# A change to a kernel

A Trainium2 kernel in Tile for eight cores. Each change is traced through the code before it is run; then its result is given, and at the end why.

## The reference

~~~python
import math
import jax, jax.numpy as jnp
from jax import lax
import numpy as np
D_MODEL = 2048
BATCH = 1
SEQ = 256
DEPTH = 1
HEAD_DIM = 128
ATTN_WIDTH = D_MODEL // 2
N_ATTN_HEADS = ATTN_WIDTH // HEAD_DIM
CONV_WIDTH = D_MODEL - ATTN_WIDTH
CONV_K = 3
IN_WIDTH = 3 * ATTN_WIDTH + 3 * CONV_WIDTH
D_FF = ((8 * D_MODEL // 3 + 255) // 256) * 256
N_MOD = 9
Q_BLOCK = 128
FFN_RES = 0.5
EPS = 1e-6
kernel_name = "hymba_stickbreak_shortconv_macaron_adaln"
def rms_norm(h):
    hf = h.astype(jnp.float32)
    hf = hf * lax.rsqrt(jnp.mean(hf * hf, axis=-1, keepdims=True) + EPS)
    return hf.astype(h.dtype)
def rms_norm_gain(h, gain):
    return rms_norm(h) * gain
def modulate(h, shift, scale):
    return h * (1.0 + scale[:, None, :]) + shift[:, None, :]
def swiglu(h, w_gu, w_down):
    gate, up = jnp.split(h @ w_gu, 2, axis=-1)
    return (jax.nn.silu(gate) * up) @ w_down
def stick_breaking_attention(q, k, v):
    seq = q.shape[2]
    inv_sqrt_d = 1.0 / math.sqrt(q.shape[-1])
    qf = q.astype(jnp.float32)
    kf = k.astype(jnp.float32)
    outs = []
    for b in range(seq // Q_BLOCK):
        t0, t1 = b * Q_BLOCK, (b + 1) * Q_BLOCK
        z = jnp.einsum('bhtd,bhsd->bhts', qf[:, :, t0:t1], kf[:, :, :t1]) * inv_sqrt_d
        t_idx = t0 + jnp.arange(Q_BLOCK)[:, None]
        s_idx = jnp.arange(t1)[None, :]
        causal = s_idx < t_idx
        log_fail = jnp.where(causal, jax.nn.log_sigmoid(-z), 0.0)
        log_tail = lax.cumsum(log_fail, axis=3, reverse=True) - log_fail
        a = jnp.where(causal, jnp.exp(jax.nn.log_sigmoid(z) + log_tail), 0.0)
        outs.append(jnp.einsum('bhts,bhsd->bhtd', a.astype(v.dtype), v[:, :, :t1]))
    return jnp.concatenate(outs, axis=2)
def causal_short_conv(u, w):
    ch = u.shape[-1]
    return lax.conv_general_dilated(
        u, w[:, None, :], window_strides=(1,), padding=[(CONV_K - 1, 0)],
        dimension_numbers=('NWC', 'WIO', 'NWC'), feature_group_count=ch)
def hybrid_mixer(h, w_in, q_norm_w, k_norm_w, conv_w, w_out):
    bsz, seq, _ = h.shape
    proj = h @ w_in
    offs = np.cumsum([ATTN_WIDTH, ATTN_WIDTH, ATTN_WIDTH, CONV_WIDTH, CONV_WIDTH])
    q, k, v, gate_b, gate_c, u = jnp.split(proj, list(offs), axis=-1)
    def heads(t):
        return t.reshape(bsz, seq, N_ATTN_HEADS, HEAD_DIM)
    q = rms_norm_gain(heads(q), q_norm_w).transpose(0, 2, 1, 3)
    k = rms_norm_gain(heads(k), k_norm_w).transpose(0, 2, 1, 3)
    v = heads(v).transpose(0, 2, 1, 3)
    attn = stick_breaking_attention(q, k, v).transpose(0, 2, 1, 3).reshape(bsz, seq, ATTN_WIDTH)
    conv = gate_b * causal_short_conv(gate_c * u, conv_w)
    return jnp.concatenate([attn, conv], axis=-1) @ w_out
def setup_float32(seed: int = 0) -> dict:
    key = jax.random.key(0)
    ks = jax.random.split(key, 13)
    f32 = jnp.float32
    def nrm(k, shape, scale):
        return jax.random.normal(k, shape, f32) * scale
    return {
        "x": nrm(ks[0], (BATCH, SEQ, D_MODEL), 1.0),
        "c": nrm(ks[1], (BATCH, D_MODEL), 1.0),
        "w_ada": nrm(ks[2], (DEPTH, D_MODEL, N_MOD * D_MODEL), 0.5 * D_MODEL ** -0.5),
        "b_ada": nrm(ks[3], (DEPTH, N_MOD * D_MODEL), 0.02),
        "w1_gu": nrm(ks[4], (DEPTH, D_MODEL, 2 * D_FF), D_MODEL ** -0.5),
        "w1_down": nrm(ks[5], (DEPTH, D_FF, D_MODEL), D_FF ** -0.5),
        "w_in": nrm(ks[6], (DEPTH, D_MODEL, IN_WIDTH), D_MODEL ** -0.5),
        "q_norm_w": 1.0 + nrm(ks[7], (DEPTH, HEAD_DIM), 0.02),
        "k_norm_w": 1.0 + nrm(ks[8], (DEPTH, HEAD_DIM), 0.02),
        "conv_w": nrm(ks[9], (DEPTH, CONV_K, CONV_WIDTH), CONV_K ** -0.5),
        "w_out": nrm(ks[10], (DEPTH, D_MODEL, D_MODEL), D_MODEL ** -0.5),
        "w2_gu": nrm(ks[11], (DEPTH, D_MODEL, 2 * D_FF), D_MODEL ** -0.5),
        "w2_down": nrm(ks[12], (DEPTH, D_FF, D_MODEL), D_FF ** -0.5),
    }
def reference_float32(x, c, w_ada, b_ada, w1_gu, w1_down, w_in, q_norm_w, k_norm_w,
              conv_w, w_out, w2_gu, w2_down):
    c_act = jax.nn.silu(c)
    for l in range(DEPTH):
        mod = c_act @ w_ada[l] + b_ada[l]
        (sh1, sc1, g1, sh2, sc2, g2, sh3, sc3, g3) = jnp.split(mod, N_MOD, axis=-1)
        h = modulate(rms_norm(x), sh1, sc1)
        x = x + FFN_RES * g1[:, None, :] * swiglu(h, w1_gu[l], w1_down[l])
        h = modulate(rms_norm(x), sh2, sc2)
        x = x + g2[:, None, :] * hybrid_mixer(h, w_in[l], q_norm_w[l], k_norm_w[l], conv_w[l], w_out[l])
        h = modulate(rms_norm(x), sh3, sc3)
        x = x + FFN_RES * g3[:, None, :] * swiglu(h, w2_gu[l], w2_down[l])
    return x
_drawn_inputs = setup_float32
def setup_float32(seed=0):
    import zlib
    import numpy as np
    out = dict(_drawn_inputs(seed))
    spreads = {}
    factors = {'q_norm_w': 28.813, 'k_norm_w': 25.244}
    for name, (base, spread) in spreads.items():
        noise = np.random.default_rng([zlib.crc32(name.encode()), seed]).standard_normal(out[name].shape)
        drawn = base * np.exp(spread * noise) if base else spread * noise
        out[name] = __import__('jax').numpy.asarray(drawn.astype(out[name].dtype))
    for name, factor in factors.items():
        out[name] = (out[name] * factor).astype(out[name].dtype)
    return out
def setup_inputs():
    return {k: jnp.asarray(v).astype(jnp.bfloat16) for k, v in setup_float32(0).items()}
def reference(**inputs):
    out = reference_float32(**{k: v.astype(jnp.float32) for k, v in inputs.items()})
    return jax.tree.map(lambda v: v.astype(jnp.bfloat16), out)
~~~

## The kernel

This version passes the check below.

~~~python
from concourse import mybir, bass
BF = mybir.dt.bfloat16
F32 = mybir.dt.float32
ACT = mybir.ActivationFunctionType
ALU = mybir.AluOpType
ET = mybir.EngineType
EPS = 1e-6
D = 2048
FF = 704
QUEUE = 800000
def input_shard_spec():
    ax = ("core_a", "core_b", "hbm")
    return {"w1_down": (None, ax, None), "w2_down": (None, ax, None), "w_in": (None, None, "core_a")}
def kernel(tc, ins, outs):
    nc = tc.nc
    out = outs[0]
    pid = None
    issued = []
    def dma(out, in_):
        i = nc.sync.dma_start(out=out, in_=in_)
        size = max(out.nbytes(), 1 << 15)
        ahead = 0
        for j, n in reversed(issued):
            ahead += n
            if ahead > QUEUE:
                tc.add_manual_dep(i.ins, j.ins.name, mybir.DependencyInfo(mybir.DependencyClass.Sync, mybir.DependencyReason.DATA), reason="load queue")
                break
        issued.append((i, size))
        return i
    v, s, g, pe = nc.vector, nc.scalar, nc.gpsimd, nc.tensor
    with tc.sbuf_pool(name="sb", bufs=1) as sb, tc.psum_pool(name="pp", bufs=8) as pp:
        def ps(cols=512, dt=F32):
            return pp.tile([128, cols], dt, name="ps", tag="ps")
        def T(shape, dt, name, **kw):
            return sb.tile(shape, dt, name=name, **kw)
        r_ss = [T([128, 8, 2], F32, "r_ss0")] + [T([128, 8, 1], F32, f"r_ss{k}") for k in range(1, 5)]
        bufU = [T([128, 2048], BF, f"bufU{h}") for h in range(2)]
        bufP = [T([128, 2048], BF, f"bufP{h}") for h in range(2)]
        bufH = [T([128, 2064 - 16 * h], BF, f"bufH{h}") for h in range(2)]
        view = lambda b, f: b[:, 0:8 * f].rearrange("p (r f) -> p r f", r=8)
        r_h1 = [view(bufU[i], 256) for i in range(2)]
        r_fin = r_h1
        r_a1 = [view(bufP[h], 256) for h in range(2)]
        r_a2 = r_a1
        r_mx = r_a1
        r_h2 = [view(bufH[h], 258 - 2 * h) for h in range(2)]
        r_h3 = r_h2
        r_ss = [r[:] for r in r_ss]
        recvs = r_ss + [b[:] for b in bufU + bufP + bufH]
        w_gu = T([128, 16, 2, FF], BF, "w_gu")
        w_mx = T([128, 16, 128], BF, "w_mx")
        w_dn = T([128, 6, D], BF, "w_dn")
        w_in = T([128, 16, 768], BF, "w_in")
        w_out = T([128, 16, 256], BF, "w_out")
        ada = {}
        ORDER = [1, 0, 2, 4, 3, 5, 7, 6, 8]
        brow = T([128, 256], BF, "brow")
        xin = T([128, 2, 256], BF, "xin")
        cin = T([128, 16], BF, "cin")
        cw = T([128, 2, 3], BF, "cw")
        sel = T([128, 8], F32, "sel")
        isat = T([128, 1], F32, "isat")
        qkw = T([128, 2], BF, "qkw")
        def load_ada(k):
            m = ORDER[k]
            ada[k] = T([128, 16, 256], BF, f"ada{k}", tag=f"ada{k % 3}")
            for a in range(4):
                dma(out=ada[k][:, 4 * a:4 * a + 4, :], in_=ins["w_ada"][0].rearrange("(p k) n -> p k n", k=16)[:, 4 * a:4 * a + 4, bass.ds(pid * 256 + D * m, 256)])
        def load_gu(w):
            wv = w_gu[:].rearrange("p (r i) h f -> p i r h f", i=2)
            gv = w.rearrange("(r i p) n -> p i r n", p=128, i=2)
            for i in range(2):
                for q in range(4):
                    for hf in range(2):
                        if small:
                            small.pop(0)()
                        dma(out=wv[:, i, 2 * q:2 * q + 2, hf, :], in_=gv[:, i, 2 * q:2 * q + 2, bass.ds(pid * FF + 5632 * hf, FF)])
        def mix_gu():
            for q in range(2):
                for hf in range(2):
                    v.tensor_copy(w_mx[:, 8 * q:8 * q + 8, 64 * hf:64 * hf + 64], w_gu[:, 8 * q:8 * q + 8, hf, 640:704])
        def load_dn(w, c0=0):
            for c in range(c0, 5):
                for e in range(2):
                    dma(out=w_dn[:, c, 1024 * e:1024 * e + 1024], in_=w[128 * c:128 * c + 128, 1024 * e:1024 * e + 1024])
            dma(out=w_dn[64:128, 5, :], in_=w[640:704, :])
        def load_cw(a):
            dma(out=cw[:, a, :], in_=ins["conv_w"][0].rearrange("k n -> n k")[bass.ds((pid & 3) * 256 + 128 * a, 128), :])
        small = [
            lambda: None,
            lambda: None,
            lambda: None,
            lambda: None,
            lambda: load_cw(0),
            lambda: load_cw(1),
            lambda: dma(out=qkw[:, 0:1], in_=ins["q_norm_w"].rearrange("o n -> n o")),
            lambda: dma(out=qkw[:, 1:2], in_=ins["k_norm_w"].rearrange("o n -> n o")),
            lambda: dma(out=isat[:], in_=sel[:, bass.ds(pid, 1)]),
        ]
        v.memset(brow[:], 0.0)
        v.memset(sel[:, 0:4], 1.0)
        v.memset(sel[:, 4:8], 0.0)
        v.memset(w_dn[0:64, 5, :], 0.0)
        for e in range(2):
            dma(out=w_dn[:, 0, 1024 * e:1024 * e + 1024], in_=ins["w1_down"][0, 0:128, 1024 * e:1024 * e + 1024])
        dma(out=cin[:], in_=ins["c"][0].rearrange("(p k) -> p k", k=16))
        pid = nc.sync.partition_id()
        dma(out=xin[:], in_=ins["x"][0].rearrange("(h p) n -> p h n", p=128)[:, :, bass.ds(pid * 256, 256)])
        load_ada(0)
        dma(out=brow[0:9, :], in_=ins["b_ada"][0].rearrange("(m n) -> m n", m=9)[:, bass.ds(pid * 256, 256)])
        load_ada(1)
        load_gu(ins["w1_gu"][0])
        load_dn(ins["w1_down"][0], 1)
        load_ada(2)
        def load_in():
            inv = ins["w_in"][0].rearrange("(k p) n -> p k n", p=128)
            for ty in range(3):
                for a in range(4):
                    dma(out=w_in[:, 4 * a:4 * a + 4, 256 * ty:256 * ty + 256], in_=inv[:, 4 * a:4 * a + 4, bass.ds((pid & 3) * 256 + 1024 * ty, 256)])
        def load_out():
            for a in range(4):
                dma(out=w_out[:, 4 * a:4 * a + 4, :], in_=ins["w_out"][0].rearrange("(k p) n -> p k n", p=128)[:, 4 * a:4 * a + 4, bass.ds(pid * 256, 256)])
        ident = T([128, 128], BF, "ident")
        identF = T([128, 128], F32, "identF")
        oneD = T([128, 128], BF, "oneD")
        onesF = T([128, 128], F32, "onesF")
        ones1 = T([128, 1], BF, "ones1")
        nhalf = T([128, 4], F32, "nhalf")
        maskM = T([128, 128], BF, "maskM")
        zer = T([128, 257], F32, "zer")
        s.preload_act_table(ACT.Silu)
        g.memset(identF[:], 0.0)
        g.affine_select(out=identF[:], in_=identF[:], compare_op=ALU.not_equal, fill=1.0, base=0, pattern=[[-1, 128]], channel_multiplier=1)
        g.memset(maskM[:], 0.0)
        g.affine_select(out=maskM[:], in_=maskM[:], compare_op=ALU.is_gt, fill=-1e30, base=0, pattern=[[-1, 128]], channel_multiplier=1)
        v.tensor_copy(ident[:], identF[:])
        v.memset(onesF[:], 1.0)
        v.memset(ones1[:], 1.0)
        v.memset(oneD[:], 1.0 / 128)
        v.memset(nhalf[:], -0.5)
        v.memset(zer[:], 0.0)
        v.memset(zer[:, 0:1], 1.0)
        with tc.collective(replica_groups=[list(range(8))], shared_outs=recvs, sems=24) as cc:
            semi = [0]
            def bcast(dst, src, a2a=False):
                sem = cc.sems[semi[0]]
                semi[0] += 1
                kw = dict(rearrange="R p S f -> S p R f") if a2a else dict(repeat="R p f -> S p R f")
                n = cc.remote_dma_broadcast_einops(dst, src[:], remote_sem=sem, **kw)
                return lambda: cc.wait_inc(sem, n, acquire=[dst])
            with tc.manual_schedule(engines={ET.PE, ET.SP, ET.Activation, ET.DVE, ET.Pool}):
                body(nc, tc, ins, out, locals())
def body(nc, tc, ins, out, L):
    v, s, g, pe = nc.vector, nc.scalar, nc.gpsimd, nc.tensor
    T, ps, bcast = L["T"], L["ps"], L["bcast"]
    ident, identF, oneD, onesF, ones1, nhalf, maskM, zer = (L[k] for k in ("ident", "identF", "oneD", "onesF", "ones1", "nhalf", "maskM", "zer"))
    w_gu, w_mx, w_dn, w_in, w_out, ada, ORDER, brow = (L[k] for k in ("w_gu", "w_mx", "w_dn", "w_in", "w_out", "ada", "ORDER", "brow"))
    xin, cin, cw, qkw, isat = (L[k] for k in ("xin", "cin", "cw", "qkw", "isat"))
    r_ss, r_h1, r_a1, r_h2, r_mx, r_h3, r_a2, r_fin = (L[k] for k in ("r_ss", "r_h1", "r_a1", "r_h2", "r_mx", "r_h3", "r_a2", "r_fin"))
    mm = pe.matmul
    load_ada, load_in, load_out, load_gu, load_dn = (L[k] for k in ("load_ada", "load_in", "load_out", "load_gu", "load_dn"))
    mix_gu = L["mix_gu"]
    cact = T([128, 16], BF, "cact")
    s.activation(cact[:], cin[:], ACT.Silu)
    def warm(n):
        p = ps()
        for _ in range(n):
            mm(p[:], lhsT=oneD[:], rhs=oneD[:].unsqueeze(1).to_broadcast([128, 4, 128]), start=True, stop=True)
    mod = {}
    def mods(k):
        m = ORDER[k]
        p = ps(2)
        for i in range(2):
            for kk in range(16):
                mm(p[:, i:i + 1], lhsT=ada[k][:, kk, 128 * i:128 * i + 128], rhs=cact[:, kk:kk + 1], start=(kk == 0), stop=False)
            mm(p[:, i:i + 1], lhsT=brow[:, 128 * i:128 * i + 128], rhs=ident[:, m:m + 1], start=False, stop=True)
        t = T([128, 2], F32, f"mod{m}")
        if m in (1, 4, 7):
            v.tensor_scalar(t[:], p[:], 1.0, None, ALU.add)
        elif m in (2, 8):
            v.tensor_scalar(t[:], p[:], 0.5, None, ALU.mult)
        else:
            v.tensor_copy(t[:], p[:])
        mod[m] = t
    X0 = T([128, 2, 256], F32, "X0", tag="Xa")
    X1 = T([128, 2, 256], F32, "X1")
    pt = ps(512, BF)
    for i in range(2):
        for h in range(2):
            pe.transpose(pt[:, 256 * i + 128 * h:256 * i + 128 * h + 128], xin[:, h, 128 * i:128 * i + 128], ident[:])
    v.tensor_copy(X0[:].rearrange("p i t -> p (i t)"), pt[:])
    def ssq_sq(k, X, halves):
        t0, t1 = 128 * halves[0], 128 * halves[-1] + 128
        sq = T([128, 2, t1 - t0], BF, f"sq{k}", tag="sq", bufs=1)
        s.activation(sq[:], X[:, :, t0:t1], ACT.Square, scale=D ** -0.5)
        return sq
    def ssq_mm(k, sq):
        n = sq.shape[-1] // 128
        p = ps(2)
        for a in range(n):
            for i in range(2):
                mm(p[:, a:a + 1], lhsT=sq[:, i, 128 * a:128 * a + 128], rhs=ones1[:], start=(i == 0), stop=(i == 1))
        ss = T([128, n], F32, f"ss{k}")
        v.tensor_scalar(ss[:], p[:, 0:n], EPS / 8, None, ALU.add)
        return bcast(r_ss[k], ss)
    def norm_recv(k, wait, n):
        wait()
        ms = T([128, n], F32, f"ms{k}")
        v.tensor_reduce(ms[:], r_ss[k].rearrange("p r n -> p n r"), mybir.AxisListType.X, ALU.add)
        r = T([128, n], F32, f"r{k}")
        g.tensor_tensor(r[:], ms[:], nhalf[:, 0:n], ALU.pow)
        p = ps(256)
        for a in range(n):
            dg = T([128, 128], F32, f"dg{k}_{a}", tag=f"dg{a}")
            v.tensor_scalar(dg[:], identF[:], r[:, a:a + 1], None, ALU.mult)
            mm(p[:, 128 * a:128 * a + 128], lhsT=onesF[:], rhs=dg[:], start=True, stop=True)
        return p
    def norm_bc(k, wait):
        p = norm_recv(k, wait, 1)
        rs = T([128, 128], F32, f"rs{k}", tag=f"rs{(k - 1) % 2}")
        s.activation(rs[:], p[:, 0:128], ACT.Copy)
        return rs
    def h_send(k, h, X, sc, sh, dst):
        n = 129 - h
        hb = T([128, 2, n], BF, f"hb{k}")
        if h == 0:
            v.tensor_copy(hb[:, :, 128:129], sh[:].rearrange("p (i o) -> p i o", o=1))
        s.activation(hb[:, 0, 0:128], X[:, 0, 128 * h:128 * h + 128], ACT.Copy, scale=sc[:, 0:1])
        v.tensor_scalar(hb[:, 1, 0:128], X[:, 1, 128 * h:128 * h + 128], sc[:, 1:2], None, ALU.mult)
        return bcast(dst, hb[:].rearrange("p i t -> p (i t)"))
    def hk(buf, h, kc):
        n = 129 - h
        return buf[h][:, kc // 2, n * (kc % 2):n * (kc % 2) + n]
    w = ssq_mm(0, ssq_sq(0, X0, [0, 1]))
    mods(0)
    load_ada(3)
    R = norm_recv(0, w, 2)
    xr = T([128, 2, 256], F32, "xr", tag="P")
    for i in range(2):
        v.tensor_tensor(xr[:, i, :], X0[:, i, :], R[:], ALU.mult)
    mods(1)
    load_ada(4)
    load_in()
    hb1 = T([128, 2, 256], BF, "hb1")
    s.activation(hb1[:, 0, :], xr[:, 0, :], ACT.Identity, scale=mod[1][:, 0:1], bias=mod[0][:, 0:1])
    v.tensor_scalar(hb1[:, 1, :], xr[:, 1, :], mod[1][:, 1:2], mod[0][:, 1:2], ALU.mult, ALU.add)
    h1w = [bcast(r_h1[i], hb1[:, i, :]) for i in range(2)]
    pg = [ps() for _ in range(6)]
    warm(8)
    for i in range(2):
        h1w[i]()
        for r in range(8):
            kc = 2 * r + i
            rhs = r_h1[i][:, r, :]
            last = kc == 15
            for c in range(5):
                for hf in range(2):
                    mm(pg[c][:, 256 * hf:256 * hf + 256], lhsT=w_gu[:, kc, hf, 128 * c:128 * c + 128], rhs=rhs,
                       start=(kc == 0 and hf == 0), stop=last, skip_group_check=True)
    mix_gu()
    for kc in range(16):
        mm(pg[5][:, 0:256], lhsT=w_mx[:, kc, :], rhs=r_h1[kc % 2][:, kc // 2, :], start=(kc == 0), stop=(kc == 15))
    act = T([128, 6, 256], BF, "act")
    v.memset(act[0:64, 5, :], 0.0)
    def glu(gp, up, dst, lo=0, src_lo=None):
        n = dst.shape[-1]
        sg = T([128, 256], F32, "sg", tag="sg", bufs=2)
        s.activation(sg[lo:128, 0:n], gp, ACT.Silu)
        v.tensor_tensor(dst, sg[lo:128, 0:n], up, ALU.mult)
    for c in range(5):
        glu(pg[c][:, 0:256], pg[c][:, 256:512], act[:, c, :])
    glu(pg[5][0:64, 0:256], pg[5][64:128, 0:256], act[64:128, 5, :], lo=64)
    load_out()
    dsrc = [T([128, 8, 256], BF, f"dsrc{h}") for h in range(2)]
    def down_q(h, q):
        p = ps()
        for b in range(4):
            kc = 4 * q + b
            for c in range(6):
                mm(p[:, 128 * b:128 * b + 128], lhsT=w_dn[:, c, 128 * kc:128 * kc + 128], rhs=act[:, c, 128 * h:128 * h + 128], start=(c == 0), stop=(c == 5))
        o = dsrc[h][:, 2 * q:2 * q + 2, :].rearrange("p s f -> p (s f)")
        if q % 2:
            s.activation(o, p[:], ACT.Copy)
        else:
            v.tensor_copy(o, p[:])
    def sum8(recv, wait):
        wait()
        p = ps(256)
        for r in range(8):
            mm(p[:], lhsT=ident[:], rhs=recv[:, r, :], start=(r == 0), stop=(r == 7))
        return p
    def resid(X, p, gain, Xp, h):
        for i in range(2):
            v.scalar_tensor_tensor(X[:, i, 128 * h:128 * h + 128], p[:, 128 * i:128 * i + 128], gain[:, i:i + 1], Xp[:, i, 128 * h:128 * h + 128], ALU.mult, ALU.add)
    s.preload_act_table(ACT.Sigmoid)
    h2w, ssw = [None, None], [None, None]
    def mid(h, w):
        p = sum8(r_a1[h], w)
        resid(X1, p, mod[2], X0, h)
    def pay(h):
        h2w[h] = h_send(1 + h, h, X1, mod[4], mod[3], r_h2[h])
        st[h]["sq"] = ssq_sq(1 + h, X1, [h])
    def mid2(h):
        ssw[h] = ssq_mm(1 + h, st[h]["sq"])
    cvg = T([128, 1], F32, "cvg")
    g.tensor_scalar(cvg[:], isat[:], -1.0, 1.0, ALU.mult, ALU.add)
    cwf = T([128, 2, 3], F32, "cwf")
    g.tensor_scalar(cwf[:], cw[:], cvg[:], None, ALU.mult)
    qkf = T([128, 1], F32, "qkf")
    g.tensor_tensor(qkf[:], qkw[:, 0:1], qkw[:, 1:2], ALU.mult)
    g.tensor_scalar(qkf[:], qkf[:], 128 ** -0.5, -1.0, ALU.mult, ALU.add)
    g.tensor_scalar(qkf[:], qkf[:], isat[:], 1.0, ALU.mult, ALU.add)
    cu = T([128, 2, 258], BF, "cu")
    g.memset(cu[:, :, 0:2], 0.0)
    cdiag = T([128, 3, 2, 128], BF, "cdiag")
    for k in range(3):
        for a in range(2):
            v.tensor_scalar(cdiag[:, k, a, :], ident[:], cwf[:, a, k:k + 1], None, ALU.mult)
    kT = T([128, 2, 256], BF, "kT")
    vS = T([128, 2, 256], BF, "vS")
    p_ = T([128, 2, 258], F32, "p_")
    P = T([128, 2, 258], F32, "P")
    shw = T([128, 3, 2], F32, "shw")
    shq = T([128, 2], F32, "shq")
    st = [dict(), dict()]
    def proj(h, slot, blocks=(0, 1)):
        if slot == 0:
            h2w[h]()
        n = 129 - h
        if 0 in blocks:
            st[h][slot] = ps()
        p = st[h][slot]
        for a in blocks:
            for kc in range(16):
                mm(p[:, n * a:n * a + n], lhsT=w_in[:, kc, 256 * slot + 128 * a:256 * slot + 128 * a + 128], rhs=hk(r_h2, h, kc), start=(kc == 0), stop=(kc == 15))
    def ev(h, slot):
        d = st[h]
        n = 129 - h
        pv = d[slot][:, 0:2 * n].rearrange("p (a t) -> p a t", a=2)
        if h == 0:
            v.tensor_copy(shw[:, slot, :].rearrange("p (a o) -> p a o", o=1), pv[:, :, 128:129])
            if slot == 0:
                v.tensor_scalar(shq[:], shw[:, 0, :], qkf[:], None, ALU.mult)
        t = T([128, 2, 128], F32, f"t{h}{slot}", tag=f"t{slot}")
        v.tensor_tensor(t[:], pv[:, :, 0:128], d["R"][:].unsqueeze(1).to_broadcast([128, 2, 128]), ALU.mult)
        if slot == 0:
            qT = T([128, 2, 128], BF, f"qT{h}")
            sq = T([128, 2, 128], BF, f"sqq{h}", tag="sqq")
            for a in range(2):
                s.activation(sq[:, a, :], t[:, a, :], ACT.Square, bias=shw[:, 0, a:a + 1])
            for a in range(2):
                s.activation(qT[:, a, :], t[:, a, :], ACT.Identity, scale=qkf[:], bias=shq[:, a:a + 1])
            d.update(qT=qT, sqq=sq)
        elif slot == 1:
            kk = T([128, 2, 128], F32, f"kk{h}", tag="kk")
            sq = T([128, 2, 128], BF, f"sqk{h}", tag="sqk")
            for a in range(2):
                s.activation(sq[:, a, :], t[:, a, :], ACT.Square, bias=shw[:, 1, a:a + 1])
            for a in range(2):
                v.tensor_scalar(kk[:, a, :], t[:, a, :], shw[:, 1, a:a + 1], None, ALU.add)
            d.update(kk=kk, sqk=sq)
        else:
            vT = T([128, 2, 128], BF, f"vT{h}")
            for a in range(2):
                s.activation(vT[:, a, :], t[:, a, :], ACT.Identity, bias=shw[:, 2, a:a + 1])
            d.update(vT=vT)
            v.tensor_tensor(cu[:, :, 2 + 128 * h:130 + 128 * h], d["kk"][:], vT[:], ALU.mult)
    def qn1(h):
        d = st[h]
        p = ps(4)
        for e, sq in enumerate((d["sqq"], d["sqk"])):
            for a in range(2):
                mm(p[:, 2 * e + a:2 * e + a + 1], lhsT=sq[:, a, :], rhs=oneD[:, 0:1], start=True, stop=True)
        ms = T([128, 4], F32, f"msk{h}")
        v.tensor_scalar(ms[:], p[:, 0:4], EPS, None, ALU.add)
        rq = T([128, 6], F32, f"rq{h}")
        g.tensor_tensor(rq[:, 0:4], ms[:], nhalf[:, 0:4], ALU.pow)
        g.tensor_scalar(rq[:, 4:6], rq[:, 0:2], -1.0, None, ALU.mult)
        d.update(rq=rq)
    def qn2(h):
        d = st[h]
        p = ps(256)
        for a in range(2):
            dg = T([128, 128], F32, f"dgk{h}{a}", tag=f"dg{a}")
            v.tensor_scalar(dg[:], identF[:], d["rq"][:, 2 + a:3 + a], None, ALU.mult)
            mm(p[:, 128 * a:128 * a + 128], lhsT=onesF[:], rhs=dg[:], start=True, stop=True)
        v.tensor_tensor(kT[:, :, 128 * h:128 * h + 128], d["kk"][:], p[:].rearrange("p (a t) -> p a t", a=2), ALU.mult)
    def vtr(h):
        d = st[h]
        p = ps(256, BF)
        for a in range(2):
            pe.transpose(p[:, 128 * a:128 * a + 128], d["vT"][:, a, :], ident[:])
        s.activation(vS[:, :, 128 * h:128 * h + 128], p[:].rearrange("p (a t) -> p a t", a=2), ACT.Copy)
    def zz(h):
        d = st[h]
        N = 128 * (h + 1)
        z = ps()
        sg = T([128, 2, 256], F32, f"sz{h}", tag="sz")
        at = T([128, 2, 256], BF, f"at{h}", tag="at")
        g.memset(p_[:, :, N:N + 1], 0.0)
        for a in range(2):
            mm(z[:, 256 * a + N - 128:256 * a + N], lhsT=ident[:], rhs=maskM[:], start=(a == 0), stop=False, skip_group_check=True)
            mm(z[:, 256 * a:256 * a + N], lhsT=d["qT"][:, a, :], rhs=kT[:, a, 0:N], start=False, stop=True, skip_group_check=True)
        for a in range(2):
            zv = z[:, 256 * a:256 * a + N]
            s.activation(p_[:, a, 0:N], zv, ACT.Sigmoid, scale=d["rq"][:, 4 + a:5 + a])
            s.activation(sg[:, a, 0:N], zv, ACT.Sigmoid, scale=d["rq"][:, a:a + 1])
            v.tensor_tensor_scan(P[:, a, 1:N + 1][:, ::-1], p_[:, a, 1:N + 1][:, ::-1], zer[:, 0:N], 0.0, ALU.mult, ALU.add)
            v.tensor_tensor(at[:, a, 0:N], sg[:, a, 0:N], P[:, a, 1:N + 1], ALU.mult)
        d.update(at=at)
    def conv(h):
        d = st[h]
        p = ps(256)
        for a in range(2):
            for k in range(3):
                mm(p[:, 128 * a:128 * a + 128], lhsT=cdiag[:, k, a, :], rhs=cu[:, a, k + 128 * h:k + 128 + 128 * h], start=(k == 0), stop=(k == 2))
        y = T([128, 256], F32, f"y{h}", tag="y")
        v.tensor_tensor(y[:], p[:], d["qT"][:].rearrange("p a t -> p (a t)"), ALU.mult)
        d.update(y=y)
    def aT(h):
        d = st[h]
        pa = ps(512, BF)
        for a in range(2):
            for b in range(h + 1):
                pe.transpose(pa[:, 256 * a + 128 * b:256 * a + 128 * b + 128], d["at"][:, a, 128 * b:128 * b + 128], ident[:])
        t_ = T([128, 2, 256], BF, f"aT{h}", tag="aT")
        N = 128 * (h + 1)
        pv = pa[:].rearrange("p (a s) -> p a s", a=2)
        s.activation(t_[:, 0, 0:N], pv[:, 0, 0:N], ACT.Copy)
        v.tensor_copy(t_[:, 1, 0:N], pv[:, 1, 0:N])
        d.update(aT=t_)
    def av(h):
        d = st[h]
        po = ps(256)
        for a in range(2):
            for b in range(h + 1):
                mm(po[:, 128 * a:128 * a + 128], lhsT=vS[:, a, 128 * b:128 * b + 128], rhs=d["aT"][:, a, 128 * b:128 * b + 128], start=(b == 0), stop=(b == h))
        ob = T([128, 256], BF, f"ob{h}")
        v.scalar_tensor_tensor(ob[:], po[:], isat[:], d["y"][:], ALU.mult, ALU.add)
        d["w"] = bcast(r_mx[h], ob)
    h3w, ss3 = [None, None], [None, None]
    X2 = T([128, 2, 256], F32, "X2", tag="Xa")
    def outp(h):
        st[h]["w"]()
        p = ps(256)
        for i in range(2):
            for kc in range(16):
                mm(p[:, 128 * i:128 * i + 128], lhsT=w_out[:, kc, 128 * i:128 * i + 128], rhs=r_mx[h][:, kc // 2, 128 * (kc % 2):128 * (kc % 2) + 128], start=(kc == 0), stop=(kc == 15))
        resid(X2, p, mod[5], X1, h)
        h3w[h] = h_send(3 + h, h, X2, mod[7], mod[6], r_h3[h])
        st[h]["sq3"] = ssq_sq(3 + h, X2, [h])
    def outp2(h):
        ss3[h] = ssq_mm(3 + h, st[h]["sq3"])
    for q in range(4):
        down_q(0, q)
    wA = bcast(r_a1[0], dsrc[0], a2a=True)
    mods(2)
    load_ada(5)
    down_q(1, 0)
    down_q(1, 1)
    mods(3)
    load_ada(6)
    mid(0, wA)
    mods(4)
    load_ada(7)
    load_gu(ins["w2_gu"][0])
    pay(0)
    down_q(1, 2)
    down_q(1, 3)
    wB = bcast(r_a1[1], dsrc[1], a2a=True)
    mid2(0)
    proj(0, 0)
    st[0]["R"] = norm_bc(1, ssw[0])
    mid(1, wB)
    pay(1)
    ev(0, 0)
    proj(0, 1)
    mid2(1)
    ev(0, 1)
    proj(0, 2)
    qn1(0)
    ev(0, 2)
    proj(1, 0)
    vtr(0)
    qn2(0)
    proj(1, 1, (0,))
    st[1]["R"] = norm_bc(2, ssw[1])
    ev(1, 0)
    zz(0)
    conv(0)
    proj(1, 1, (1,))
    ev(1, 1)
    proj(1, 2, (0,))
    aT(0)
    qn1(1)
    proj(1, 2, (1,))
    av(0)
    ev(1, 2)
    mods(5)
    load_ada(8)
    load_dn(ins["w2_down"][0])
    qn2(1)
    vtr(1)
    mods(6)
    zz(1)
    s.preload_act_table(ACT.Silu)
    conv(1)
    mods(7)
    outp(0)
    aT(1)
    outp2(0)
    av(1)
    act2 = act
    shg = T([128, 11], F32, "shg")
    late = T([128, 6144], F32, "late", tag="w_in")
    pgs = [None, None]
    rs3 = [None, None]
    def blk(h, j):
        n, per = 129 - h, 3 + h
        return pgs[h][j // per], n * (j % per)
    def up2(h, ki):
        kc = 2 * (ki % 8) + ki // 8
        n = 129 - h
        if ki == 0:
            h3w[h]()
            pgs[h] = [ps() for _ in range(4 - h)]
        for j in range(10):
            p, o = blk(h, j)
            mm(p[:, o:o + n], lhsT=w_gu[:, kc, j % 2, 128 * (j // 2):128 * (j // 2) + 128], rhs=hk(r_h3, h, kc),
               start=(ki == 0 and o == 0), stop=(ki == 15), skip_group_check=True)
    def up2_mix(h):
        n = 129 - h
        p, o = blk(h, 10)
        for kc in range(16):
            mm(p[:, o:o + n], lhsT=w_mx[:, kc, :], rhs=hk(r_h3, h, kc), start=(kc == 0 and o == 0), stop=(kc == 15), skip_group_check=True)
    def glu2(h):
        n, per = 129 - h, 3 + h
        rs = rs3[h]
        tt = late[:, 1536 * h:1536 * h + 1408].rearrange("p (j t) -> p j t", t=128)
        done = 0
        for q in range(4 - h):
            m = min(per, 11 - per * q)
            pv = pgs[h][q][:, 0:n * m].rearrange("p (j t) -> p j t", t=n)
            if h == 0:
                v.tensor_copy(shg[:, per * q:per * q + m].rearrange("p (j o) -> p j o", o=1), pv[:, :, 128:129])
            v.tensor_tensor(tt[:, per * q:per * q + m, :], pv[:, :, 0:128], rs[:].unsqueeze(1).to_broadcast([128, m, 128]), ALU.mult)
            while done < 6 and (2 * done + 1 if done < 5 else 10) < per * q + m:
                c = done
                done += 1
                jg, ju = (2 * c, 2 * c + 1) if c < 5 else (10, 10)
                lo = 0 if c < 5 else 64
                hi = 128 if c < 5 else 64
                sg = T([128, 256], F32, "sg", tag="sg", bufs=2)
                s.activation(sg[lo:128, 0:128], tt[0:hi, jg, :], ACT.Silu, bias=shg[0:hi, jg:jg + 1])
                v.scalar_tensor_tensor(act2[lo:128, c, 128 * h:128 * h + 128], tt[lo:128, ju, :], shg[lo:128, ju:ju + 1], sg[lo:128, 0:128], ALU.add, ALU.mult)
    LAG = 4
    for k in range(16 + LAG):
        if k < 16:
            up2(0, k)
        if k == 1:
            outp(1)
            rs3[0] = norm_bc(3, ss3[0])
            outp2(1)
        if k >= LAG:
            up2(1, k - LAG)
        if k == 10:
            rs3[1] = norm_bc(4, ss3[1])
        if k == 15:
            mix_gu()
            up2_mix(0)
            glu2(0)
    up2_mix(1)
    glu2(1)
    mods(8)
    pG = ps(256)
    for i in range(2):
        dg = T([128, 128], F32, f"dgg{i}", tag=f"dg{i}")
        v.tensor_scalar(dg[:], identF[:], mod[8][:, i:i + 1], None, ALU.mult)
        mm(pG[:, 128 * i:128 * i + 128], lhsT=onesF[:], rhs=dg[:], start=True, stop=True)
    G3 = late[:, 3072:3328]
    s.activation(G3, pG[:], ACT.Copy)
    X2t = late[:, 4096:4608].rearrange("p (h f) -> p h f", h=2)
    for h in range(2):
        px = ps(256)
        for i in range(2):
            mm(px[:, 128 * i:128 * i + 128], lhsT=X2[:, i, 128 * h:128 * h + 128], rhs=identF[:], start=True, stop=True)
        s.activation(X2t[:, h, :], px[:], ACT.Copy)
    pd = [None, None]
    for c in (0, 1, 2, 3, 4, 5):
        for h in range(2):
            if c == 0:
                pd[h] = [ps() for _ in range(4)]
            for n in range(4):
                mm(pd[h][n][:], lhsT=act2[:, c, 128 * h:128 * h + 128], rhs=w_dn[:, c, 512 * n:512 * n + 512], start=(c == 0), stop=(c == 5))
    dw = []
    for h in range(2):
        for n in range(4):
            o = dsrc[h][:, 2 * n:2 * n + 2, :].rearrange("p s f -> p (s f)")
            if n % 2:
                s.activation(o, pd[h][n][:], ACT.Copy)
            else:
                v.tensor_copy(o, pd[h][n][:])
        dw.append(bcast(r_a2[h], dsrc[h], a2a=True))
    fw = []
    for h in range(2):
        p = sum8(r_a2[h], dw[h])
        t = late[:, 3328 + 256 * h:3584 + 256 * h]
        v.tensor_tensor(t, p[:], G3, ALU.mult)
        fo = T([128, 256], BF, f"fo{h}")
        v.tensor_tensor(fo[:], t, X2t[:, h, :], ALU.add)
        fw.append(bcast(r_fin[h], fo))
    for h in range(2):
        fw[h]()
        nc.sync.dma_start(out=out[0, 128 * h:128 * h + 128, :], in_=r_fin[h].rearrange("p r f -> p (r f)"))
~~~

## The check

Each version is built for the chip and then run in the instruction-level simulator with its race detector on. The run must end, and the outputs must be finite and agree with the reference within bounds. A version can fail by a data race, a semaphore race, a deadlock, NaN or inf, wrong values, a read of memory that it has not written, or a refusal by the build. The simulator fills memory that was never written with NaN and refuses most reads of bytes that still belong to an earlier tile. Tile gives a tile its slot at its first write; tiles of one tag take their slots in the order in which the code first writes them, while other ready work may be reordered; a deadlock over slots is found when the kernel is built.

## Change 1, to the kernel above

~~~diff
--- before.py
+++ after.py
@@ -33,17 +33,17 @@
             return pp.tile([128, cols], dt, name="ps", tag="ps")
         def T(shape, dt, name, **kw):
             return sb.tile(shape, dt, name=name, **kw)
-        r_ss = [T([128, 8, 2], F32, "r_ss0")] + [T([128, 8, 1], F32, f"r_ss{k}") for k in range(1, 5)]
+        r_ss = [T([128, 8, 2], F32, "r_ss0")]
         bufU = [T([128, 2048], BF, f"bufU{h}") for h in range(2)]
         bufP = [T([128, 2048], BF, f"bufP{h}") for h in range(2)]
-        bufH = [T([128, 2064 - 16 * h], BF, f"bufH{h}") for h in range(2)]
+        bufH = [T([128, 2080 - 16 * h], BF, f"bufH{h}") for h in range(2)]
         view = lambda b, f: b[:, 0:8 * f].rearrange("p (r f) -> p r f", r=8)
         r_h1 = [view(bufU[i], 256) for i in range(2)]
         r_fin = r_h1
         r_a1 = [view(bufP[h], 256) for h in range(2)]
         r_a2 = r_a1
         r_mx = r_a1
-        r_h2 = [view(bufH[h], 258 - 2 * h) for h in range(2)]
+        r_h2 = [view(bufH[h], 260 - 2 * h) for h in range(2)]
         r_h3 = r_h2
         r_ss = [r[:] for r in r_ss]
         recvs = r_ss + [b[:] for b in bufU + bufP + bufH]
@@ -194,19 +194,24 @@
         sq = T([128, 2, t1 - t0], BF, f"sq{k}", tag="sq", bufs=1)
         s.activation(sq[:], X[:, :, t0:t1], ACT.Square, scale=D ** -0.5)
         return sq
-    def ssq_mm(k, sq):
+    def ssq_mm(sq, dst, split=False):
         n = sq.shape[-1] // 128
         p = ps(2)
         for a in range(n):
             for i in range(2):
                 mm(p[:, a:a + 1], lhsT=sq[:, i, 128 * a:128 * a + 128], rhs=ones1[:], start=(i == 0), stop=(i == 1))
-        ss = T([128, n], F32, f"ss{k}")
-        v.tensor_scalar(ss[:], p[:, 0:n], EPS / 8, None, ALU.add)
-        return bcast(r_ss[k], ss)
-    def norm_recv(k, wait, n):
-        wait()
+        if split:
+            v.tensor_scalar(dst[:, 0:1], p[:, 0:1], EPS / 8, None, ALU.add)
+            v.scalar_tensor_tensor(dst[:, 1:2], p[:, 0:1], EPS / 8, dst[:, 0:1], ALU.add, ALU.subtract)
+        else:
+            v.tensor_scalar(dst, p[:, 0:n], EPS / 8, None, ALU.add)
+    def norm_recv(k, src, split=False):
+        n = 1 if split else src.shape[-1]
         ms = T([128, n], F32, f"ms{k}")
-        v.tensor_reduce(ms[:], r_ss[k].rearrange("p r n -> p n r"), mybir.AxisListType.X, ALU.add)
+        if split:
+            v.tensor_reduce(ms[:], src, mybir.AxisListType.XY, ALU.add)
+        else:
+            v.tensor_reduce(ms[:], src.rearrange("p r n -> p n r"), mybir.AxisListType.X, ALU.add)
         r = T([128, n], F32, f"r{k}")
         g.tensor_tensor(r[:], ms[:], nhalf[:, 0:n], ALU.pow)
         p = ps(256)
@@ -215,26 +220,34 @@
             v.tensor_scalar(dg[:], identF[:], r[:, a:a + 1], None, ALU.mult)
             mm(p[:, 128 * a:128 * a + 128], lhsT=onesF[:], rhs=dg[:], start=True, stop=True)
         return p
-    def norm_bc(k, wait):
-        p = norm_recv(k, wait, 1)
+    def norm_bc(k, h):
+        p = norm_recv(k, r_h2[h][:, :, 258 - 2 * h:260 - 2 * h], True)
         rs = T([128, 128], F32, f"rs{k}", tag=f"rs{(k - 1) % 2}")
         s.activation(rs[:], p[:, 0:128], ACT.Copy)
         return rs
-    def h_send(k, h, X, sc, sh, dst):
+    def h_send(k, h, X, sc, sh, dst, fill=lambda: None):
         n = 129 - h
-        hb = T([128, 2, n], BF, f"hb{k}")
+        hb = T([128, 2 * n + 2], BF, f"hb{k}", tag=f"hb{h}")
+        hv = hb[:, 0:2 * n].rearrange("p (i t) -> p i t", i=2)
+        x = X[:, :, 128 * h:128 * h + 128]
+        sq = ssq_sq(k, X, [h])
         if h == 0:
-            v.tensor_copy(hb[:, :, 128:129], sh[:].rearrange("p (i o) -> p i o", o=1))
-        s.activation(hb[:, 0, 0:128], X[:, 0, 128 * h:128 * h + 128], ACT.Copy, scale=sc[:, 0:1])
-        v.tensor_scalar(hb[:, 1, 0:128], X[:, 1, 128 * h:128 * h + 128], sc[:, 1:2], None, ALU.mult)
-        return bcast(dst, hb[:].rearrange("p i t -> p (i t)"))
+            v.tensor_copy(hv[:, :, 128:129], sh[:].rearrange("p (i o) -> p i o", o=1))
+        s.activation(hv[:, 0, 0:128], x[:, 0, :], ACT.Copy, scale=sc[:, 0:1])
+        v.tensor_scalar(hv[:, 1, 0:128], x[:, 1, :], sc[:, 1:2], None, ALU.mult)
+        fill()
+        ssq_mm(sq, hb[:, 2 * n:2 * n + 2], True)
+        return bcast(dst, hb)
     def hk(buf, h, kc):
         n = 129 - h
         return buf[h][:, kc // 2, n * (kc % 2):n * (kc % 2) + n]
-    w = ssq_mm(0, ssq_sq(0, X0, [0, 1]))
+    ss0 = T([128, 2], F32, "ss0")
+    ssq_mm(ssq_sq(0, X0, [0, 1]), ss0[:])
+    w = bcast(r_ss[0], ss0)
     mods(0)
     load_ada(3)
-    R = norm_recv(0, w, 2)
+    w()
+    R = norm_recv(0, r_ss[0])
     xr = T([128, 2, 256], F32, "xr", tag="P")
     for i in range(2):
         v.tensor_tensor(xr[:, i, :], X0[:, i, :], R[:], ALU.mult)
@@ -297,11 +310,8 @@
     def mid(h, w):
         p = sum8(r_a1[h], w)
         resid(X1, p, mod[2], X0, h)
-    def pay(h):
-        h2w[h] = h_send(1 + h, h, X1, mod[4], mod[3], r_h2[h])
-        st[h]["sq"] = ssq_sq(1 + h, X1, [h])
-    def mid2(h):
-        ssw[h] = ssq_mm(1 + h, st[h]["sq"])
+    def pay(h, fill=lambda: None):
+        h2w[h] = h_send(1 + h, h, X1, mod[4], mod[3], r_h2[h], fill)
     cvg = T([128, 1], F32, "cvg")
     g.tensor_scalar(cvg[:], isat[:], -1.0, 1.0, ALU.mult, ALU.add)
     cwf = T([128, 2, 3], F32, "cwf")
@@ -440,17 +450,14 @@
         d["w"] = bcast(r_mx[h], ob)
     h3w, ss3 = [None, None], [None, None]
     X2 = T([128, 2, 256], F32, "X2", tag="Xa")
-    def outp(h):
+    def outp(h, fill=lambda: None):
         st[h]["w"]()
         p = ps(256)
         for i in range(2):
             for kc in range(16):
                 mm(p[:, 128 * i:128 * i + 128], lhsT=w_out[:, kc, 128 * i:128 * i + 128], rhs=r_mx[h][:, kc // 2, 128 * (kc % 2):128 * (kc % 2) + 128], start=(kc == 0), stop=(kc == 15))
         resid(X2, p, mod[5], X1, h)
-        h3w[h] = h_send(3 + h, h, X2, mod[7], mod[6], r_h3[h])
-        st[h]["sq3"] = ssq_sq(3 + h, X2, [h])
-    def outp2(h):
-        ss3[h] = ssq_mm(3 + h, st[h]["sq3"])
+        h3w[h] = h_send(3 + h, h, X2, mod[7], mod[6], r_h3[h], fill)
     for q in range(4):
         down_q(0, q)
     wA = bcast(r_a1[0], dsrc[0], a2a=True)
@@ -464,27 +471,23 @@
     mods(4)
     load_ada(7)
     load_gu(ins["w2_gu"][0])
-    pay(0)
-    down_q(1, 2)
+    pay(0, lambda: down_q(1, 2))
     down_q(1, 3)
     wB = bcast(r_a1[1], dsrc[1], a2a=True)
-    mid2(0)
     proj(0, 0)
-    st[0]["R"] = norm_bc(1, ssw[0])
+    st[0]["R"] = norm_bc(1, 0)
+    ev(0, 0)
     mid(1, wB)
-    pay(1)
-    ev(0, 0)
-    proj(0, 1)
-    mid2(1)
+    pay(1, lambda: proj(0, 1))
     ev(0, 1)
     proj(0, 2)
     qn1(0)
     ev(0, 2)
     proj(1, 0)
+    st[1]["R"] = norm_bc(2, 1)
+    qn2(0)
     vtr(0)
-    qn2(0)
     proj(1, 1, (0,))
-    st[1]["R"] = norm_bc(2, ssw[1])
     ev(1, 0)
     zz(0)
     conv(0)
@@ -492,24 +495,21 @@
     ev(1, 1)
     proj(1, 2, (0,))
     aT(0)
+    proj(1, 2, (1,))
     qn1(1)
-    proj(1, 2, (1,))
     av(0)
     ev(1, 2)
     mods(5)
     load_ada(8)
     load_dn(ins["w2_down"][0])
+    mods(6)
+    mods(7)
     qn2(1)
     vtr(1)
-    mods(6)
     zz(1)
     s.preload_act_table(ACT.Silu)
     conv(1)
-    mods(7)
-    outp(0)
-    aT(1)
-    outp2(0)
-    av(1)
+    outp(0, lambda: (aT(1), av(1)))
     act2 = act
     shg = T([128, 11], F32, "shg")
     late = T([128, 6144], F32, "late", tag="w_in")
@@ -558,48 +558,45 @@
         if k < 16:
             up2(0, k)
         if k == 1:
+            rs3[0] = norm_bc(3, 0)
             outp(1)
-            rs3[0] = norm_bc(3, ss3[0])
-            outp2(1)
         if k >= LAG:
             up2(1, k - LAG)
         if k == 10:
-            rs3[1] = norm_bc(4, ss3[1])
+            rs3[1] = norm_bc(4, 1)
+        if k == 11:
+            mods(8)
+            pG = ps(256)
+            for i in range(2):
+                dg = T([128, 128], F32, f"dgg{i}", tag=f"dg{i}")
+                v.tensor_scalar(dg[:], identF[:], mod[8][:, i:i + 1], None, ALU.mult)
+                mm(pG[:, 128 * i:128 * i + 128], lhsT=onesF[:], rhs=dg[:], start=True, stop=True)
+            G3 = late[:, 3072:3328]
+            s.activation(G3, pG[:], ACT.Copy)
+            X2t = late[:, 4096:4608].rearrange("p (h f) -> p h f", h=2)
+            for h in range(2):
+                px = ps(256)
+                for i in range(2):
+                    mm(px[:, 128 * i:128 * i + 128], lhsT=X2[:, i, 128 * h:128 * h + 128], rhs=identF[:], start=True, stop=True)
+                s.activation(X2t[:, h, :], px[:], ACT.Copy)
         if k == 15:
             mix_gu()
             up2_mix(0)
             glu2(0)
     up2_mix(1)
     glu2(1)
-    mods(8)
-    pG = ps(256)
-    for i in range(2):
-        dg = T([128, 128], F32, f"dgg{i}", tag=f"dg{i}")
-        v.tensor_scalar(dg[:], identF[:], mod[8][:, i:i + 1], None, ALU.mult)
-        mm(pG[:, 128 * i:128 * i + 128], lhsT=onesF[:], rhs=dg[:], start=True, stop=True)
-    G3 = late[:, 3072:3328]
-    s.activation(G3, pG[:], ACT.Copy)
-    X2t = late[:, 4096:4608].rearrange("p (h f) -> p h f", h=2)
-    for h in range(2):
-        px = ps(256)
-        for i in range(2):
-            mm(px[:, 128 * i:128 * i + 128], lhsT=X2[:, i, 128 * h:128 * h + 128], rhs=identF[:], start=True, stop=True)
-        s.activation(X2t[:, h, :], px[:], ACT.Copy)
-    pd = [None, None]
-    for c in (0, 1, 2, 3, 4, 5):
-        for h in range(2):
-            if c == 0:
-                pd[h] = [ps() for _ in range(4)]
-            for n in range(4):
-                mm(pd[h][n][:], lhsT=act2[:, c, 128 * h:128 * h + 128], rhs=w_dn[:, c, 512 * n:512 * n + 512], start=(c == 0), stop=(c == 5))
     dw = []
     for h in range(2):
+        pd = [ps() for _ in range(4)]
+        for c in range(6):
+            for n in range(4):
+                mm(pd[n][:], lhsT=act2[:, c, 128 * h:128 * h + 128], rhs=w_dn[:, c, 512 * n:512 * n + 512], start=(c == 0), stop=(c == 5))
         for n in range(4):
             o = dsrc[h][:, 2 * n:2 * n + 2, :].rearrange("p s f -> p (s f)")
             if n % 2:
-                s.activation(o, pd[h][n][:], ACT.Copy)
+                s.activation(o, pd[n][:], ACT.Copy)
             else:
-                v.tensor_copy(o, pd[h][n][:])
+                v.tensor_copy(o, pd[n][:])
         dw.append(bcast(r_a2[h], dsrc[h], a2a=True))
     fw = []
     for h in range(2):
~~~

### Trace

1. Hunks in order.
 - `r_ss` keeps only entry 0; `bufH` is 2080/2064 columns; `r_h2` rows are 260/258.
 - `ssq_mm(sq, dst, split)` writes its sum to `dst`; `norm_recv(k, src, split)` no longer waits.
 - `norm_bc(k, h)` reads the tail of `r_h2[h]`. `h_send` packs payload and sum into one tile under tag `hb{h}`, with a `fill` between.
 - `mid2` and `outp2` go. The body order moves: `ev(0, 0)`, `qn2(0)`, `norm_bc(2, 1)`, `qn1(1)`, `mods(6)`, `mods(7)`, `aT(1)`, `av(1)`.
 - In the loop, `norm_bc(3, 0)` precedes `outp(1)`; `mods(8)`, `pG` and `X2t` move to k == 11. The last down projection runs one half at a time.

2. Shapes. For h=0, n=129 and `hb` has 2·129+2 = 260 columns; 8·260 = 2080, the new `bufH0`. For h=1, n=128 gives 258, and 8·258 = 2064. The norm slice is 258:260 for h=0 and 256:258 for h=1, which are exactly columns 2n and 2n+1. `hk` ends at n·1+n = 258 or 256, so no matmul operand includes the sums.

3. Is every byte of `hb` written before the send? For h=0, `hv[:, :, 128:129]` gets the shift, `hv[:, 0, 0:128]` comes from ScalarE, `hv[:, 1, 0:128]` from VectorE, and the two tail columns from `ssq_mm`. For h=1 the two 128-column blocks fill 0:256. Nothing is left as NaN.

4. The split sum. `dst[:, 0:1]` is the bf16 rounding of p+EPS/8, and the second instruction stores the remainder, (p+EPS/8) − `dst[:, 0:1]`. Hi plus lo keeps about 16 significant bits, and the receiver reduces eight pairs into an F32 `ms`. An error near 2^-17 is far below bf16 output precision. EPS/8 is counted once per core, because lo is the difference from the same sum. Operands: `p` is the only PSUM input, `dst` is SBUF, and the output is bf16 in SBUF at byte 516 or 512, so the 2-byte alignment the Trainium skill's SBUF page asks for holds. The reduce over `XY` takes [128, 8, 2] to one value per partition, free-axis only, so it suits VectorE. The second instruction reads what the first wrote on one engine; the skill's VectorE page says such a read needs a semaphore, and Tile tracks that overlap within tile `hb`.

5. Which wait covers the sums now? The old `norm_recv` began with `wait()`. For the first norm, `w()` stands directly before `norm_recv(0, r_ss[0])`. `norm_bc(1, 0)` follows `proj(0, 0)`, which calls `h2w[0]()`; `norm_bc(2, 1)` follows `proj(1, 0)`, which calls `h2w[1]()`. `norm_bc(3, 0)` is at k=1, after `h3w[0]()` in `up2(0, 0)` at k=0. `norm_bc(4, 1)` is at k=10, after `up2(1, 0)` at k=4. Each wait carries `acquire=[dst]` with the full 260- or 258-wide view, so the VectorE reduce overlaps an acquired region and depends on it as the matmuls do.

6. Could a peer's h3 overwrite sums still being read? A core sends `h3[0]` after `st[0]["w"]()`, which needs `ob0` from all eight cores. On each peer, the reduce of `r_h2[0]` feeds `ms1`, `r1`, `rs1`, then `ev(0, …)`, and through `qT`, `kT` and `vS` reaches `ob0`. All three projections are also upstream of it. The same chain through `rs2` and `ob1` protects `bufH1`. The data chain orders the new read.

7. The earlier `dw[0]`. It writes `bufP0` on peers, last read as `r_mx[0]` in their `outp(0)`. The send needs `act2` for half 0, hence `r_h3[0]` from every core, and each core's `h3[0]` follows its `outp(0)` matmuls through `resid`. `dw[1]` is guarded likewise by `h3[1]`. Moving h=0 ahead loses no ordering.

8. Semaphore indices. Broadcasts are now 1 (ss) + 2 (h1) + 2 (a1) + 2 (h2) + 2 (mx) + 2 (h3) + 2 (a2) + 2 (fin) = 15, below 24, each with its own semaphore. Inside `outp(0)`, `av(1)` takes its index before `h3[0]` does, identically on every core.

9. Tags. `hb1` in the first norm (512 columns), `hb2` and `hb4` can share `hb1`, written in that code order; the second `hb1` name and `hb3` share `hb0`. Each later write waits for a send issued earlier in code. `sq` has one slot, but `sq1` is consumed by `ssq_mm` inside the same `h_send`, before `sq2` is written. The space total falls.

10. PSUM through the loop. k=0 takes 4 banks for `pgs[0]`; k=1 takes short-lived ones for norm, `outp` and ssq; k=4 adds 3, making 7. At k=10 the norm takes the eighth and frees it after the `rs` activation. At k=11 `mods(8)`, `pG`, then `px` twice use that eighth bank in turn, each evacuated by an instruction earlier in code than the next tile's first write. Is there a cycle? `dgg0` needs `mod[8]`, already evacuated, and its `dg0` slot was released by norm 4's matmul. None. At the end, half 0 takes 4 banks and half 1 takes 4; `sum8` follows their copies.

11. Fills. `pay(0)` runs `down_q(1, 2)` with `dsrc1` already begun and `act` ready. `pay(1)` runs `proj(0, 1)`, whose slot is not 0, so no second wait occurs. `outp(0)` runs `aT(1)` and `av(1)`: `at1` is from `zz(1)`, `y` from `conv(1)`, `vS` from `vtr(1)`, all earlier. `ob1` does not wait for any `h3`, so no cross-core cycle arises.

12. Moved reads. `ev(0, 0)` follows its `R`. `qn2(0)` needs `kk0` and `rq0`, from `ev(0, 1)` and `qn1(0)`; `kk1` comes later, in `ev(1, 1)`. `qn1(1)` needs `sqq1` and `sqk1`, from `ev(1, 0)` and `ev(1, 1)`. `mods(6)` and `mods(7)` use `ada6` and `ada7`, whose loads were issued long before; they give mod 7 and mod 6 ahead of `outp(0)`. `ada8` is loaded after `mods(5)` frees that tag and is read at k=11.

13. `late` is now first written by `G3` at k=11. The last `w_in` reads were in `proj(1, 2, (1,))`. Its ranges 0:1408, 1536:2944, 3072:3328, 3328:3840 and 4096:4608 are disjoint. `X2` half 1 was written by `outp(1)` at k=1, before k=11 reads it.

14. Weighing: no fault survives. The riskiest new access is the VectorE reduce of the tail of `r_h2[h]` without its own wait; `h2w[h]()` or `h3w[h]()` with `acquire=[dst]`, earlier in code, closes it. A small doubt remains over how the builder takes the `XY` output shape. The forecast is a pass.

Verdict before the run: it passes the check (chance of passing: 88 in 100).

### Result

The version passed the check.

## Why change 1 passed

A near version produced NaN or inf:

~~~text
concourse.bass_interp.WorkerFailure: Worker process crashed during simulation: 6 (exit code 1)
Worker 6 raised bass_rust.NonfiniteError: hb1_899 has 1 nan elements, 0.0030048076923076925%
~~~

From that version to this one:

~~~diff
--- before.py
+++ after.py
@@ -195,5 +195,5 @@
         s.activation(sq[:], X[:, :, t0:t1], ACT.Square, scale=D ** -0.5)
         return sq
-    def ssq_mm(sq, dst):
+    def ssq_mm(sq, dst, split=False):
         n = sq.shape[-1] // 128
         p = ps(2)
@@ -201,9 +201,16 @@
             for i in range(2):
                 mm(p[:, a:a + 1], lhsT=sq[:, i, 128 * a:128 * a + 128], rhs=ones1[:], start=(i == 0), stop=(i == 1))
-        v.tensor_scalar(dst, p[:, 0:n], EPS / 8, None, ALU.add)
-    def norm_recv(k, src):
-        n = src.shape[-1]
+        if split:
+            v.tensor_scalar(dst[:, 0:1], p[:, 0:1], EPS / 8, None, ALU.add)
+            v.scalar_tensor_tensor(dst[:, 1:2], p[:, 0:1], EPS / 8, dst[:, 0:1], ALU.add, ALU.subtract)
+        else:
+            v.tensor_scalar(dst, p[:, 0:n], EPS / 8, None, ALU.add)
+    def norm_recv(k, src, split=False):
+        n = 1 if split else src.shape[-1]
         ms = T([128, n], F32, f"ms{k}")
-        v.tensor_reduce(ms[:], src.rearrange("p r n -> p n r"), mybir.AxisListType.X, ALU.add)
+        if split:
+            v.tensor_reduce(ms[:], src, mybir.AxisListType.XY, ALU.add)
+        else:
+            v.tensor_reduce(ms[:], src.rearrange("p r n -> p n r"), mybir.AxisListType.X, ALU.add)
         r = T([128, n], F32, f"r{k}")
         g.tensor_tensor(r[:], ms[:], nhalf[:, 0:n], ALU.pow)
@@ -215,5 +222,5 @@
         return p
     def norm_bc(k, h):
-        p = norm_recv(k, r_h2[h][:, :, 258 - 2 * h:260 - 2 * h].bitcast(F32))
+        p = norm_recv(k, r_h2[h][:, :, 258 - 2 * h:260 - 2 * h], True)
         rs = T([128, 128], F32, f"rs{k}", tag=f"rs{(k - 1) % 2}")
         s.activation(rs[:], p[:, 0:128], ACT.Copy)
@@ -230,5 +237,5 @@
         v.tensor_scalar(hv[:, 1, 0:128], x[:, 1, :], sc[:, 1:2], None, ALU.mult)
         fill()
-        ssq_mm(sq, hb[:, 2 * n:2 * n + 2].bitcast(F32))
+        ssq_mm(sq, hb[:, 2 * n:2 * n + 2], True)
         return bcast(dst, hb)
     def hk(buf, h, kc):
~~~

The place likeliest to break is the norm sum that now rides in the last two bf16 columns of `hb`. The near version wrote it through `hb[:, 2 * n:2 * n + 2].bitcast(F32)`, so one column held the lower 16 bits of an fp32 number. Those bits can have a bf16 exponent of all ones.

The message fits: `hb1_899` has 1 NaN element, and 0.0030048% is 1 in 33280 = 128 × 260, the size of `hb` for h = 0. The count is of 260 two-byte elements per partition, so the bytes were tested as bf16, the dtype of the view `src[:]` through which `bcast` reads `hb`; the message does not print the column, but the lines that differ touch only the sum in the tail and its reading.

The passing version stores two real bf16 values: `dst[:, 0:1]` is the rounded sum and `dst[:, 1:2]` the remainder, `ALU.add, ALU.subtract`. Both are finite, and the receiver reduces eight pairs over `XY` into an F32 `ms`.

The rule behind the message: an operand that an instruction or a DMA reads is in general checked for finiteness, in the dtype of the view through which it is read, and the source of this broadcast is. On a chip the fp32 view would probably carry the bits unharmed; not run.

The sums need no wait of their own: `cc.wait_inc` executes nothing, but `acquire=[dst]` makes later accesses of `r_h2[h]` wait, and the reduce lies in that range.

The trace in hindsight. The forecast was right. Step 4 decided it, with step 3: both tail columns receive rounded bf16 numbers. It judged the split by precision and did not name the raw-bit hazard that the split avoids. Step 4's bytes 516 and 512 are those of the rounded sum; the second instruction writes the remainder at byte 518 or 514, which is 2-byte aligned as well. The recounts hold: 260 and 258 columns, 15 broadcasts below 24, seven banks plus one at k = 10, disjoint `late` ranges. Step 9's "can share" rests on an unprinted default for a tag. The pass settles step 14's doubt about the `XY` reduce's output shape.

To carry over. When a float32 value is packed into a bf16 tile to ride along with a payload and is read there through a bf16 view, check whether its halves are finite as bf16; a rounded value plus its remainder keeps them so.
